# A change to a kernel

A Trainium2 kernel in Tile. Each change is traced through the code before it is run; then its result is given, and at the end why.

## The inputs

From the reference program:

~~~python
D_MODEL = 2048
BATCH = 1
SEQ = 512
DEPTH = 1
PLE_DIM = 256
HG_HEADS = 8
HG_DK = 128
HG_DV = 128
HG_WIDTH = HG_HEADS * HG_DK
HG_CHUNK = 64
MLA_HEADS = 8
MLA_NOPE = 128
MLA_ROPE = 64
MLA_V = 128
MLA_Q_LORA = 512
MLA_KV_LORA = 512
MLA_QK = MLA_NOPE + MLA_ROPE
ROPE_THETA = 10000.0
ATTN_BLOCK = 128
PEER_HEADS = 8
PEER_NKEYS = 128
PEER_N = PEER_NKEYS * PEER_NKEYS
PEER_QDIM = 256
PEER_TOPK = 16
PEER_BLOCK = 128
IN_SIZES = (HG_WIDTH, HG_WIDTH, HG_WIDTH, HG_WIDTH,
            MLA_Q_LORA, MLA_KV_LORA, MLA_ROPE, D_MODEL, D_MODEL)
IN_WIDTH = 4 * HG_WIDTH + MLA_Q_LORA + MLA_KV_LORA + MLA_ROPE + 2 * D_MODEL
NORM_EPS = 1e-6
MASK_VALUE = -1e30
kernel_name = "hybrid_hgrn2_mla_peer_block"
_drawn_inputs = setup_inputs
def setup_inputs(seed: int = 0) -> dict:
    key = jax.random.key(seed)
    ks = jax.random.split(key, 24)
    f32 = jnp.float32
    def nrm(k, shape, scale):
        return jax.random.normal(k, shape, f32) * scale
    def gain(k, shape):
        return 1.0 + 0.05 * jax.random.normal(k, shape, f32)
    L, D = DEPTH, D_MODEL
    return {
        "x": nrm(ks[0], (BATCH, SEQ, D), 1.0),
        "p": nrm(ks[1], (DEPTH, BATCH, SEQ, PLE_DIM), 1.0),
        "positions": jnp.broadcast_to(jnp.arange(SEQ, dtype=jnp.int32), (BATCH, SEQ)),
        "norm_mix": gain(ks[2], (L, D)),
        "w_in": nrm(ks[3], (L, D, IN_WIDTH), D ** -0.5),
        "lb_logits": nrm(ks[4], (DEPTH + 1, HG_WIDTH), 0.5),
        "hg_norm": gain(ks[5], (L, HG_WIDTH)),
        "mla_q_norm": gain(ks[6], (L, MLA_Q_LORA)),
        "mla_kv_norm": gain(ks[7], (L, MLA_KV_LORA)),
        "w_uq": nrm(ks[8], (L, MLA_Q_LORA, MLA_HEADS * MLA_QK), MLA_Q_LORA ** -0.5),
        "w_ukv": nrm(ks[9], (L, MLA_KV_LORA, MLA_HEADS * (MLA_NOPE + MLA_V)), MLA_KV_LORA ** -0.5),
        "w_a": nrm(ks[10], (L, HG_WIDTH, D), HG_WIDTH ** -0.5),
        "w_b": nrm(ks[11], (L, MLA_HEADS * MLA_V, D), (MLA_HEADS * MLA_V) ** -0.5),
        "w_o": nrm(ks[12], (L, D, D), D ** -0.5),
        "norm_ffn": gain(ks[13], (L, D)),
        "peer_wq": nrm(ks[14], (L, D, PEER_HEADS * PEER_QDIM), D ** -0.5),
        "peer_k1": nrm(ks[15], (L, PEER_NKEYS, PEER_QDIM // 2), (PEER_QDIM // 2) ** -0.5),
        "peer_k2": nrm(ks[16], (L, PEER_NKEYS, PEER_QDIM // 2), (PEER_QDIM // 2) ** -0.5),
        "peer_u": nrm(ks[17], (L, PEER_N, D), D ** -0.5),
        "peer_v": nrm(ks[18], (L, PEER_N, D), PEER_HEADS ** -0.5),
        "norm_ple": gain(ks[19], (L, D)),
        "w_pg": nrm(ks[20], (L, D, D), D ** -0.5),
        "w_pe": nrm(ks[21], (L, PLE_DIM, D), PLE_DIM ** -0.5),
        "norm_final": gain(ks[22], (D,)),
    }
def setup_inputs(seed=0):
    import zlib
    import numpy as np
    out = dict(_drawn_inputs(seed))
    spreads = {}
    factors = {'mla_q_norm': 5.445,
     'mla_kv_norm': 4.662,
     'norm_ple': 95.568,
     'hg_norm': 6.267,
     'norm_ffn': 3.33}
    for name, (base, spread) in spreads.items():
        noise = np.random.default_rng([zlib.crc32(name.encode()), seed]).standard_normal(out[name].shape)
        drawn = base * np.exp(spread * noise) if base else spread * noise
        out[name] = __import__('jax').numpy.asarray(drawn.astype(out[name].dtype))
    for name, factor in factors.items():
        out[name] = (out[name] * factor).astype(out[name].dtype)
    return out
~~~

## The kernel

This version passes the check below. Parts that the changes do not touch are left out, as marked.

~~~python
import math
from contextlib import ExitStack
import numpy as np
import concourse.bass as bass
import concourse.tile as tile
from concourse import mybir
from concourse._compat import with_exitstack
F32 = mybir.dt.float32
F32R = mybir.dt.float32r
U32 = mybir.dt.uint32
I32 = mybir.dt.int32
AF = mybir.ActivationFunctionType
OP = mybir.AluOpType
AX = mybir.AxisListType
PSUM = bass.MemoryType.PSUM
DRAM = bass.MemoryType.DRAM
T = 512
D = 2048
KT = 16
NA = 128
NB = T - NA
NJ = 8
RAW, SPLIT = 4, 4
TC = 32
EPS = 1e-6
NEG = -1e30
TWO_PI = 2.0 * math.pi
def _pieces(value, count, bits):
    out, rest = [], value
    for _ in range(count - 1):
        m, e = math.frexp(rest)
        p = math.ldexp(math.floor(m * 2 ** bits), e - bits)
        out.append(p)
        rest -= p
    out.append(float(np.float32(rest)))
    return out
@with_exitstack
def kernel_body(ctx: ExitStack, tc: tile.TileContext, a, dbg=None):
    nc = tc.nc
    dbg = dbg or {}
    V, S, G, TE = nc.vector, nc.scalar, nc.gpsimd, nc.tensor
    def flat(t):
        return t.rearrange("p a b -> p (a b)")
    const = ctx.enter_context(tc.tile_pool(name="const", bufs=1, side="left"))
    ws = ctx.enter_context(tc.tile_pool(name="ws", bufs=1, side="left"))
    tmp = ctx.enter_context(tc.tile_pool(name="tmp", bufs=2, side="left"))
    psA = ctx.enter_context(tc.tile_pool(name="psA", bufs=4, space=PSUM))
    psB = ctx.enter_context(tc.tile_pool(name="psB", bufs=4, space=PSUM))
    dram = ctx.enter_context(tc.tile_pool(name="dram", bufs=1, space=DRAM))
    def acc():
        return psA.tile([128, 512], F32, name="acc")
    def mx():
        return psB.tile([128, 512], F32, name="mx")
    def t2(name="t2", bufs=6):
        return tmp.tile([128, 512], F32, name="t2", bufs=bufs)
    class Ring:
        def __init__(self, pool, n, shape, dt, name):
            self.tiles = [pool.tile(shape, dt, name=f"{name}{i}") for i in range(n)]
            self.at = 0
        def __call__(self):
            t = self.tiles[self.at % len(self.tiles)]
            self.at += 1
            return t
# ... lines 64 to 67 left out
        def __init__(self, src, now=True):
            self.raw, self.parts = [], []
            for h in range(2):
                raw = raws()
                nc.sync.dma_start(raw, src[:, h * 1024:(h + 1) * 1024])
                self.raw.append(raw)
            if now:
                self.split()
        def split(self):
            for raw in self.raw:
                hi, lo = his(), los()
                S.activation(hi, raw, AF.Copy)
                V.tensor_tensor(lo, raw, hi.bitcast(F32), op=OP.subtract)
                self.parts.append((hi, lo))
        def part(self, i, n):
            w = 2048 // n
            h, o = divmod(i * w, 1024)
            hi, lo = self.parts[h]
            return hi[:, o:o + w], lo[:, o:o + w]
    class Ahead:
        def __init__(self, srcs):
            self.srcs = list(srcs)
            self.loaded, self.ready = [], []
            self.load()
            self.load()
            self.split()
        def load(self):
            if self.srcs:
                self.loaded.append(Stream(self.srcs.pop(0), now=False))
        def split(self):
            if self.loaded:
                w = self.loaded.pop(0)
                w.split()
                self.ready.append(w)
        def step(self):
            self.load()
            self.split()
            return self.ready.pop(0)
    def mm3(out, lh, ll, rh, rl, start, stop):
        TE.matmul(out, lhsT=lh, rhs=rh, start=start, stop=False)
        TE.matmul(out, lhsT=lh, rhs=rl, start=False, stop=False)
        TE.matmul(out, lhsT=ll, rhs=rh, start=False, stop=stop)
    def split(hi, lo, src, gain=None):
        if gain is None:
            S.activation(hi, src, AF.Copy)
            V.tensor_tensor(lo, src, hi.bitcast(F32), op=OP.subtract)
        else:
            S.activation(hi, src, AF.Copy, scale=gain)
            V.scalar_tensor_tensor(lo, src, gain, hi.bitcast(F32), op0=OP.mult, op1=OP.subtract)
    def cols_proj(src, xh, xl, kt=KT):
        w = Stream(src)
        ps = acc()
        for k in range(kt):
            mm3(ps, *w.part(k, kt), xh[:, k], xl[:, k], k == 0, k == kt - 1)
        return ps
    def rows_proj(srcs, blocks, before=None):
# ... lines 124 to 136 left out
    def rstd_cols(ss, n, name):
        nb = ss.shape[-1]
        rc = tmp.tile([128, 4], F32, name=name, bufs=1)[:, :nb]
        m = tmp.tile([128, 4], F32, name="rc_m", bufs=1)[:, :nb]
        t = tmp.tile([128, 4], F32, name="rc_t", bufs=1)[:, :nb]
# ... lines 142 to 149 left out
    def sums_over_features(sq):
        ps = mx()
        for b in range(4):
            TE.matmul(ps[:, b:b + 1], lhsT=sq[:, b * 128:(b + 1) * 128], rhs=ones[:, :1],
                      start=True, stop=True)
        return ps[:, :4]
    def rows_of(rc, out):
        nb = rc.shape[-1]
        dg = t2()[:, :nb * 128]
        for b in range(nb):
            V.tensor_scalar(dg[:, b * 128:(b + 1) * 128], ident, rc[:, b:b + 1], None, op0=OP.mult)
        ps = mx()[:, :nb * 128]
        TE.matmul(ps, lhsT=ones, rhs=dg, start=True, stop=True)
        S.activation(out, ps, AF.Copy)
        return out
    class SumSq:
        def __init__(self, acc=None):
            self.acc = tmp.tile([128, T], F32, name="sqacc", bufs=1) if acc is None else acc
            self.n = 0
        def add(self, x):
            if self.n == 0:
                S.activation(self.acc, x, AF.Square)
            else:
                s = t2()
                S.activation(s, x, AF.Square)
                V.tensor_tensor(self.acc, self.acc, s, op=OP.add)
            self.n += 1
    def dump(name, src):
        if name in dbg:
            nc.sync.dma_start(dbg[name], src)
    cst = const.tile([128, 770], F32, name="cst")
# ... lines 181 to 183 left out
    tril = const.tile([128, 128], U32, name="tril")
    gains = const.tile([128, 80], F32, name="gains")
# ... lines 186 to 188 left out
    ones = const.tile([128, 128], F32, name="ones")
    V.memset(ones, 1.0)
    eps = const.tile([128, 1], F32, name="eps")
    V.memset(eps, EPS)
    V.tensor_copy(tril, CM[:, 128:256])
    ga_s = [dram.tile([128, T], F32, name=f"ga{i}") for i in range(16)]
    gb_s = [dram.tile([128, T], F32, name=f"gb{i}") for i in range(16)]
    oa_s = [dram.tile([128, T], F32, name=f"oa{i}") for i in range(8)]
    ob_s = [dram.tile([128, T], F32, name=f"ob{i}") for i in range(8)]
    x1_s = [dram.tile([128, T], F32, name=f"x1s{i}") for i in range(16)]
    sc_s = [dram.tile([128, 2048], F32, name=f"sc{i}") for i in range(4)]
    pe_s = [dram.tile([128, T], F32, name=f"pe{i}") for i in range(16)]
    z_s = dram.tile([128 // NJ, 128, NJ, NB], F32, name="z_s")
    G_s = dram.tile([NB // TC, 128, 128 * TC], F32, name="G_s")
    xpool = tc.alloc_tile_pool(name="xpool", bufs=1, side="right")
    xh = xpool.tile([128, KT, T], F32R, name="xh")
    xl = xpool.tile([128, KT, T], F32R, name="xl")
    def x_chunk(k):
        r = t2()
        nc.sync.dma_start(r, a["xT"][k])
        split(xh[:, k], xl[:, k], r, g_mix[:, k:k + 1])
    xblocks = [(xh[:, :, b * 128:(b + 1) * 128], xl[:, :, b * 128:(b + 1) * 128]) for b in range(4)]
    hg = tc.alloc_tile_pool(name="hg", bufs=1, side="left")
    ss = tmp.tile([128, 4], F32, name="ss", bufs=1)
    ss2 = tmp.tile([128, 2, 4], F32, name="ss2", bufs=1)
    def x_stats():
        for b in range(4):
            for h in range(2):
                xr = raws()
                nc.sync.dma_start(xr, a["x"][b * 128:(b + 1) * 128, h * 1024:(h + 1) * 1024])
                S.activation(xr, xr, AF.Square, accum_out=ss2[:, h, b:b + 1])
        V.tensor_tensor(ss, ss2[:, 0], ss2[:, 1], op=OP.add)
        rc = rstd_cols(ss, D, "rc_mix")
        rr = const.tile([128, T], F32, name="rr_mix")
        rows_of(rc, rr)
        return rc, rr
    def lower_bound(cs):
        lbt = hg.tile([128, 2, 512], F32, name="lbt")
# ... lines 227 to 240 left out
    for i in range(2):
        t = hg.tile([128, 4, 128], F32, name=f"abuf{i}")
# ... lines 243 to 245 left out
    for hh in range(2):
# ... lines 247 to 252 left out
        g_t = hg.tile([128, 4, 512], F32, name="g_t")
        k_t = hg.tile([128, 4, 512], F32, name="k_t")
        v_t = hg.tile([128, 4, 512], F32, name="v_t")
        qT = hg.tile([128, 4, T], F32, name="qT")
        ogT = hg.tile([128, 4, T], F32, name="ogT")
# ... lines 258 to 280 left out
        for h in range(4):
# ... lines 282 to 285 left out
            kT = hg.tile([128, T], F32, name="kT", bufs=4)
# ... lines 287 to 294 left out
        for h in range(4):
            head = hh * 4 + h
            hs = slice(h * 128, (h + 1) * 128)
            e1 = hg.tile([128, 4, 128], F32, name="e1", bufs=2)
            e3 = hg.tile([128, 4, 128], F32, name="e3", bufs=1)
            qe = hg.tile([128, T], F32, name="qe", bufs=1)
            e2 = hg.tile([128, 4, 128], F32, name="e2", bufs=2)
# ... lines 302 to 321 left out
            for n in range(7):
                dS = psB.tile([128, 512], F32, name="mx")
# ... lines 324 to 326 left out
                st = hg.tile([128, 128], F32, name="st", bufs=10)
# ... lines 328 to 354 left out
    def gate_proj(src, dst):
        ps = cols_proj(src, xh, xl)
        t = t2()
        V.tensor_tensor(t, ps, rr_mix, op=OP.mult)
        nc.sync.dma_start(dst, t)
    ml = tc.alloc_tile_pool(name="ml", bufs=1, side="left")
    lat = {}
    for name, src, gain in (("q", "w_mq", g_q), ("kv", "w_mkv", g_kv)):
        ch = ml.tile([128, 4, T], F32R, name=f"ch_{name}")
        cl = ml.tile([128, 4, T], F32R, name=f"cl_{name}")
# ... lines 365 to 372 left out
        rr = ml.tile([128, T], F32, name=f"rr_{name}")
        rows_of(rc, rr)
        lat[name] = (ch, cl, rc, rr)
    cosT = ml.tile([128, T], F32, name="cosT")
    sinT = ml.tile([128, T], F32, name="sinT")
    pos_i = tmp.tile([128, T], I32, name="t2", bufs=6)
# ... lines 379 to 394 left out
    krope = ml.tile([128, T], F32, name="krope")
# ... lines 396 to 411 left out
    for hp in range(4):
        w = Stream(a["w_uq"][hp])
        def lat_cols(c, rh, rl):
            ps = acc()
            s = slice(c * 128, c * 128 + 128)
            for k in range(4):
                hi, lo = w.part(k, 4)
                mm3(ps, hi[:, s], lo[:, s], rh[:, k], rl[:, k], k == 0, k == 3)
            return ps
        qn = ml.tile([128, 2, T], F32, name="qn", bufs=2)
        qr = ml.tile([128, T], F32, name="qr", bufs=2)
        kn = ml.tile([128, 2, T], F32, name="kn", bufs=2)
        vv = ml.tile([128, 4, 256], F32, name="vv", bufs=2)
# ... lines 425 to 446 left out
        for c in range(2):
# ... lines 448 to 450 left out
            for qb in range(4):
# ... lines 452 to 457 left out
                st = tmp.tile([128, 4], F32, name="sm", bufs=4)
# ... lines 459 to 483 left out
    opool = tc.alloc_tile_pool(name="opool", bufs=1, side="right")
    ypool = tc.alloc_tile_pool(name="ypool", bufs=1, side="left")
    oh = opool.tile([128, 16, T], F32R, name="oh")
    ol = opool.tile([128, 16, T], F32R, name="ol")
    for i in range(16):
        r = t2()
        nc.sync.dma_start(r, (oa_s + ob_s)[i])
        split(oh[:, i], ol[:, i], r)
    yh = ypool.tile([128, 16, T], F32R, name="yh")
    yl = ypool.tile([128, 16, T], F32R, name="yl")
    for mt in range(0, 16, 2):
        ps = []
        for src, o in (("w_a", 0), ("w_b", 8)):
            w = Stream(a[src][mt // 2])
            for m in range(2):
                p = acc()
                for k in range(8):
                    mm3(p, *w.part(m * 8 + k, 16), oh[:, o + k], ol[:, o + k], k == 0, k == 7)
                ps.append(p)
        for m in range(2):
            ga, gb = t2(), t2()
            nc.sync.dma_start(ga, ga_s[mt + m])
            nc.sync.dma_start(gb, gb_s[mt + m])
            S.activation(ga, ga, AF.Sigmoid)
            S.activation(gb, gb, AF.Sigmoid)
            V.tensor_tensor(ga, ga, ps[m], op=OP.mult)
            V.tensor_tensor(gb, gb, ps[2 + m], op=OP.mult)
            V.tensor_tensor(ga, ga, gb, op=OP.add)
            split(yh[:, mt + m], yl[:, mt + m], ga)
            dump(f"y{mt + m}", ga)
    opool.release()
    x1pool = tc.alloc_tile_pool(name="x1pool", bufs=1, side="right")
    x1 = x1pool.tile([128, 16, T], F32, name="x1")
    sq = SumSq()
    for mt in range(16):
        r = t2()
        nc.sync.dma_start(r, a["xT"][mt])
        ps = cols_proj(a["w_o"][mt], yh, yl)
        V.tensor_tensor(x1[:, mt], ps, r, op=OP.add)
        sq.add(x1[:, mt])
        nc.sync.dma_start(x1_s[mt], x1[:, mt])
        dump(f"x1{mt}", x1[:, mt])
    ph = x1pool.tile([128, 2, T], F32R, name="ph")
    pl = x1pool.tile([128, 2, T], F32R, name="pl")
    for k in range(2):
        r = t2()
        nc.sync.dma_start(r, a["pT"][k])
        split(ph[:, k], pl[:, k], r)
    for m in range(16):
        if m % 8 == 0:
            w = Stream(a["w_pe"][m // 8])
        pe_ps = mx()
        for k in range(2):
            mm3(pe_ps, *w.part((m % 8) * 2 + k, 16), ph[:, k], pl[:, k], k == 0, k == 1)
        t = t2()
        S.activation(t, pe_ps, AF.Copy)
        nc.sync.dma_start(pe_s[m], t)
    ypool.release()
    hpool = tc.alloc_tile_pool(name="hpool", bufs=1, side="left")
    hBh = hpool.tile([128, 16, NB], F32R, name="hBh")
    hBl = hpool.tile([128, 16, NB], F32R, name="hBl")
    hrow = hpool.tile([128, D], F32, name="hrow")
    rc = rstd_cols(sums_over_features(sq.acc), D, "rc_ffn")
    hApool = tc.alloc_tile_pool(name="hApool", bufs=1, side="left")
    hAh = hApool.tile([128, 16, NA], F32R, name="hAh")
    hAl = hApool.tile([128, 16, NA], F32R, name="hAl")
    rr = rows_of(rc, x1pool.tile([128, T], F32, name="rr_ffn"))
    for c in range(4):
        hT_ps = mx()
        for k in range(4):
            kt = c * 4 + k
            t = t2()
            V.scalar_tensor_tensor(t, x1[:, kt], g_ffn[:, kt:kt + 1], rr, op0=OP.mult, op1=OP.mult)
            split(hAh[:, kt], hAl[:, kt], t[:, :NA])
            split(hBh[:, kt], hBl[:, kt], t[:, NA:])
            TE.transpose(hT_ps[:, k * 128:k * 128 + 128], t[:, :NA], ident)
        S.activation(hrow[:, c * 512:(c + 1) * 512], hT_ps, AF.Copy)
    dump("hrow", hrow)
    x1pool.release()
    gpool = tc.alloc_tile_pool(name="gpool", bufs=1, side="right")
    upool = tc.alloc_tile_pool(name="upool", bufs=1, side="right")
    kk_t = upool.tile([128, 2, 128], F32, name="kk_t")
    nc.scalar.dma_start(kk_t, a["kT"].rearrange("h c k -> c h k"))
    hblocks = [(hAh, hAl)] + [(hBh[:, :, b * 128:(b + 1) * 128], hBl[:, :, b * 128:(b + 1) * 128])
                              for b in range(3)]
    def topk16(val, idx, src, width):
        scr = upool.tile([128, 256], F32, name="scr", bufs=2)
        V.max(val[:, 0:8], src)
        V.max_index(idx[:, 0:8], val[:, 0:8], src)
        V.match_replace(scr[:, :width], val[:, 0:8], src, -3.0e38)
        V.max(val[:, 8:16], scr[:, :width])
        V.max_index(idx[:, 8:16], val[:, 8:16], scr[:, :width])
    scores_A = []
    def topk(b, i1o, i2o, gate):
        t = {}
        def start():
            t["scores"] = upool.tile([128, 16, 128], F32, name="scores")
            if b:
                nc.sync.dma_start(flat(t["scores"]), sc_s[b])
            else:
                scores_A.append(t["scores"])
            for n, shape, dt in (("val", [128, 16, 16], F32), ("idx", [128, 16, 16], U32),
                                 ("idf", [128, 16, 16], F32), ("cv", [128, 8, 16], F32),
                                 ("ci", [128, 8, 16], U32), ("cu", [128, 2, 8, 16], U32),
                                 ("cf", [128, 2, 8, 16], F32), ("sm8", [128, 8], F32)):
                t[n] = upool.tile(shape, dt, name=n)
        def halves(i):
            for k in range(i, i + 2):
                topk16(t["val"][:, k], t["idx"][:, k], t["scores"][:, k], 128)
        def cands(h):
            v4 = t["val"].rearrange("p (h s) k -> p h s k", s=2)
            cand = t2().rearrange("p (h x y) -> p h x y", h=2, x=16)
            for c in range(1):
                V.tensor_tensor(cand[:, c], v4[:, h + c, 0, :, None].to_broadcast([128, 16, 16]),
                                v4[:, h + c, 1, None, :].to_broadcast([128, 16, 16]), op=OP.add)
            for c in range(1):
                topk16(t["cv"][:, h + c], t["ci"][:, h + c], flat(cand[:, c]), 256)
        def decode():
            V.tensor_copy(flat(t["idf"]), flat(t["idx"]))
            V.tensor_scalar(t["cu"][:, 0], t["ci"], 4, None, op0=OP.logical_shift_right)
            V.tensor_scalar(t["cu"][:, 1], t["ci"], 15, None, op0=OP.bitwise_and)
            V.tensor_copy(t["cf"], t["cu"])
        def lookup(s, h0, out):
            i4 = t["idf"].rearrange("p (h s) k -> p h s k", s=2)
            for h in range(h0, h0 + 2):
                eq = t2().rearrange("p (x y) -> p x y", y=16)[:, :16]
                V.tensor_tensor(eq, t["cf"][:, s, h, :, None].to_broadcast([128, 16, 16]),
                                iota[:, None, :16].to_broadcast([128, 16, 16]), op=OP.is_equal)
                V.tensor_tensor(eq, eq, i4[:, h, s, None, :].to_broadcast([128, 16, 16]), op=OP.mult)
                V.tensor_reduce(out[:, h * 16:h * 16 + 16], eq, axis=AX.X, op=OP.add)
        def gates():
            cv = t["cv"]
            g3 = gate.rearrange("p (h k) -> p h k", k=16)
            V.tensor_tensor(g3, cv, cv[:, :, 0:1].to_broadcast([128, 8, 16]), op=OP.subtract)
            S.activation(gate, gate, AF.Exp)
            V.tensor_reduce(t["sm8"], g3, axis=AX.X, op=OP.add)
            V.reciprocal(t["sm8"], t["sm8"])
            V.tensor_tensor(g3, g3, t["sm8"][:, :, None].to_broadcast([128, 8, 16]), op=OP.mult)
        steps = [(0, start)]
        steps += [(2.5, lambda i=i: halves(i)) for i in range(0, 16, 2)]
        steps += [(2.5, lambda h=h: cands(h)) for h in range(8)]
        steps += [(1, decode)]
        steps += [(2, lambda s=s, h=h, o=o: lookup(s, h, o)) for s, o in ((0, i1o), (1, i2o)) for h in (0, 2, 4, 6)]
        steps += [(2, gates)]
        return steps
    gateA = gpool.tile([128, 128], F32, name="gateA")
    eA = gpool.tile([128, 128], U32, name="eA")
    zA = gpool.tile([128, 128], F32, name="zA")
    def prep_A():
        i1 = upool.tile([128, 128], F32, name="i1", bufs=2)
        i2 = upool.tile([128, 128], F32, name="i2", bufs=2)
        def experts():
            V.scalar_tensor_tensor(i1, i1, 128.0, i2, op0=OP.mult, op1=OP.add)
            V.tensor_copy(eA, i1)
            gather(a["peer_u"], 0)
            gather(a["peer_u"], 1)
            dump("eA", eA)
            dump("gateA", gateA)
        return topk(0, i1, i2, gateA) + [(1, experts)]
    rows = Ring(gpool, 2, [128, D], F32, "row")
    in_flight = {}
    def gather(tab, s):
        row = rows()
        G.indirect_dma_start(out=row, out_offset=None, in_=tab,
                             in_offset=bass.IndirectOffsetOnAxis(ap=eA[:, s:s + 1], axis=0))
        in_flight[s] = row
    def dot_u(s):
        row = in_flight.pop(s)
        V.scalar_tensor_tensor(row, row, 1.0, hrow, op0=OP.mult, op1=OP.mult,
                               accum_out=zA[:, s:s + 1])
        if s + 2 < 128:
            gather(a["peer_u"], s + 2)
        else:
            gather(a["peer_v"], s + 2 - 128)
    hkT, nhkT = {}, {}
    after_pe, after_pe_next, hold = [], [], [0]
    def prep_B(b):
        i1 = upool.tile([128, 128], F32, name="i1", bufs=2)
        i2 = upool.tile([128, 128], F32, name="i2", bufs=2)
        gt = upool.tile([128, 128], F32, name="gt", bufs=1)
        def turn():
            hkT[b] = upool.tile([128, 3, 128], F32, name="hkT", bufs=2)
            nhkT[b] = upool.tile([128, 128], F32, name="nhkT", bufs=2)
            def pe():
                ps = mx()
                for n, t in enumerate((i1, i2, gt)):
                    TE.transpose(ps[:, n * 128:n * 128 + 128], t, ident)
                def act():
                    S.activation(flat(hkT[b]), ps[:, :384], AF.Copy)
                    S.activation(nhkT[b], ps[:, :128], AF.Copy, scale=-1.0)
                return act
            after_pe.append(lambda: after_pe_next.append(pe))
            hold[0] = 2
        return topk(b + 1, i1, i2, gt) + [(0, turn)]
    stage = [None]
    def gate_tokens(t0):
        if t0 % TC == 0:
            stage[0] = upool.tile([128, 128, TC], F32, name="stage", bufs=1)
        st = stage[0]
        hot = []
        for i in range(4):
            b, t = divmod(t0 + i, 128)
            l = upool.tile([128, 128], F32, name="ohl", bufs=6)
            r = upool.tile([128, 128], F32, name="ohr", bufs=6)
            S.activation(l, iota, AF.Abs, bias=nhkT[b][:, t:t + 1])
            S.activation(l, l, AF.Relu, scale=-1.0, bias=ones[:, :1])
            V.tensor_scalar(r, iota, hkT[b][:, 1, t:t + 1], hkT[b][:, 2, t:t + 1],
                            op0=OP.is_equal, op1=OP.mult)
            hot.append((l, r))
        def pe():
            ps = mx()
            for i, (l, r) in enumerate(hot):
                TE.matmul(ps[:, i * 128:i * 128 + 128], lhsT=l, rhs=r, start=True, stop=True)
            def act():
                o = t0 % TC
                S.activation(st[:, :, o:o + 4], ps.rearrange("p (t j) -> p j t", t=4), AF.Copy)
                if o == TC - 4:
                    nc.scalar.dma_start(G_s[t0 // TC], flat(st))
            return act
        after_pe.append(pe)
    def merge(*lists):
        order = [((i + 0.5) / len(l), n, i) for n, l in enumerate(lists) for i in range(len(l))]
        return [lists[n][i] for _, n, i in sorted(order)]
    quads = [[(2, lambda t=t: gate_tokens(t)) for t in range(b * 128, (b + 1) * 128, 4)] for b in range(3)]
    first = prep_A()
    work = prep_B(0) + merge(prep_B(1), quads[0]) + merge(prep_B(2), quads[1]) + quads[2]
    total = sum(c for c, _ in work)
    ordered = tc.manual_schedule()
    ordered.__enter__()
    NU = 128
    NGRP = 128 // NJ
    ahead = Ahead([a["wq"][cg, q] for cg in range(4) for q in range(4)] + [a["uT"][j] for j in range(NU)]
                  + [a["vB"][divmod(n, 8)] for n in range(128)] + [a["w_pg"][i] for i in range(16)])
    first.pop(0)[1]()
    def scores_evac(ps):
        qs = []
        for b in range(4):
            q = t2()
            S.activation(q, ps[b], AF.Copy)
            qs.append(q)
        return qs
    def scores_turn(qs):
        out = []
        for q in qs:
            qT_ps = mx()
            for i in range(4):
                s = slice(i * 128, i * 128 + 128)
                TE.transpose(qT_ps[:, s], q[:, s], ident)
            q2 = t2()
            V.tensor_copy(q2, qT_ps)
            out.append(q2)
        return out
    def scores_mul(cg, q2s):
        for b, q2 in enumerate(q2s):
            sc_ps = mx()
            for i in range(4):
                s = slice(i * 128, i * 128 + 128)
                TE.matmul(sc_ps[:, s], lhsT=q2[:, s], rhs=kk_t[:, i % 2], start=True, stop=True)
            if b == 0:
                S.activation(flat(scores_A[0][:, cg * 4:cg * 4 + 4]), sc_ps, AF.Copy)
            else:
                sc = t2()
                S.activation(sc, sc_ps, AF.Copy)
                nc.scalar.dma_start(sc_s[b][:, cg * 512:(cg + 1) * 512], sc)
    by_group = [[first[2 * cg], first[2 * cg + 1], first[8 + 2 * cg], first[9 + 2 * cg]] for cg in range(4)]
    rest = first[16:]
    pending = None
    for cg in range(4):
        ps = [acc() for _ in range(4)]
        for kq in range(4):
            w = ahead.step()
            if kq == 3 and cg:
                for _, f in by_group[cg - 1]:
                    f()
            for k in range(4):
                hi, lo = w.part(k, 4)
                kt = kq * 4 + k
                for b, (bh, bl) in enumerate(hblocks):
                    TE.matmul(ps[b], lhsT=bh[:, kt], rhs=hi, start=kt == 0, stop=False)
                    TE.matmul(ps[b], lhsT=bh[:, kt], rhs=lo, start=False, stop=False)
                    TE.matmul(ps[b], lhsT=bl[:, kt], rhs=hi, start=False, stop=kt == KT - 1)
            if cg and kq == 0:
                pending = scores_turn(pending)
            if cg and kq == 1:
                scores_mul(cg - 1, pending)
        pending = scores_evac(ps)
    hApool.release()
    spent = 0.0
    late = []
    NF = 5
    dots = list(range(128))
    def finish(z, j):
        zg = t2()[:, :NB]
        S.activation(zg, z, AF.Gelu)
        nc.scalar.dma_start(z_s[j // NJ, :, j % NJ], zg)
    upool_open = True
    zts = gts = ahs = als = None
    NQ = 4
    aT, parts_in = {}, {}
    def act_load(grp, q):
        js = slice(q * NQ, (q + 1) * NQ)
        zt, gt = zts(), gts()
        nc.sync.dma_start(zt, z_s[grp, :, js])
        o = (grp * NJ + q * NQ) * TC
        nc.sync.dma_start(gt.rearrange("p t j i -> p t (j i)"),
                          G_s.rearrange("t p x -> p t x")[:, :, o:o + NQ * TC])
        parts_in[grp, q] = (zt, gt)
    def act_mul(grp, j):
        zt, gt = parts_in[grp, j // NQ]
        zj = zt[:, j % NQ].rearrange("p (t i) -> p t i", i=TC)
        V.tensor_tensor(zj, zj, gt[:, :, j % NQ], op=OP.mult)
    def act_split(grp, j):
        zt, _ = parts_in[grp, j // NQ]
        aT[grp, j] = (ahs(), als())
        split(*aT[grp, j], zt[:, j % NQ])
    for j in range(NU):
        cur = ahead.step()
        for f in late:
            f()
        late = []
        if j == 2:
            for _, f in by_group[3]:
                f()
        elif 2 < j < NF:
            for _, f in rest[:5] if j == 3 else rest[5:]:
                f()
        elif j >= NF:
            n = j + 1 - NF
            hold[0] = max(0, hold[0] - 1)
            while work and spent < total * n / (NU - 6 - NF) and not hold[0]:
                c, f = work.pop(0)
                f()
                spent += c
            while dots and 128 - len(dots) < 128 * n / (NU - 1 - NF):
                dot_u(dots.pop(0))
        z = acc()[:, :NB]
        for k in range(KT):
            mm3(z, *cur.part(k, KT), hBh[:, k], hBl[:, k], k == 0, k == KT - 1)
        late.append(lambda z=z, j=j: finish(z, j))
        if j == 0:
            pending = scores_turn(pending)
        if j == 1:
            scores_mul(3, pending)
        todo = after_pe + after_pe_next
        after_pe.clear()
        after_pe_next.clear()
        for f in todo:
            g = f()
            if g:
                late.append(g)
        if not work and upool_open and j >= NU - 4:
            for f in late[1:]:
                f()
            late = late[:1]
            upool.release()
            upool_open = False
            vwA = tc.alloc_tile_pool(name="vwA", bufs=1, side="right")
            zts = Ring(vwA, 2, [128, 4, NB], F32, "zt")
            gts = Ring(vwA, 2, [128, NB // TC, 4, TC], F32, "gt")
            vwB = tc.alloc_tile_pool(name="vwB", bufs=1, side="right")
            ahs = Ring(vwB, NJ, [128, NB], F32R, "ah")
            als = Ring(vwB, NJ, [128, NB], F32R, "al")
            for q in range(NJ // NQ):
                act_load(0, q)
        elif not upool_open:
            for _ in range(4):
                if len(aT) < NJ:
                    q = len(aT)
                    act_mul(0, q)
                    act_split(0, q)
    for f in late:
        f()
    assert not work and not dots and not upool_open
    dump("zA", zA)
    hpool.release()
    V_ = tc.alloc_tile_pool(name="vpool", bufs=1, side="left")
    outA = V_.tile([128, D], F32, name="outA")
    x2 = V_.tile([128, 16, T], F32, name="x2")
    accT = x2[:, :, NA:]
    coef = V_.tile([128, 128], F32, name="coef")
    vwC = tc.alloc_tile_pool(name="vwC", bufs=1, side="left")
    for r, name in ((ahs, "ah"), (als, "al")):
        r.tiles = [r.tiles[(r.at + i) % NJ] for i in range(NJ)]
        r.tiles = r.tiles + [vwC.tile([128, NB], F32R, name=f"{name}x{i}") for i in range(NJ)]
        r.at = NJ
    assert len(aT) == NJ
    def axpy_v(s):
        row = in_flight.pop(s)
        if s == 0:
            V.tensor_scalar(outA, row, coef[:, 0:1], None, op0=OP.mult)
        else:
            V.scalar_tensor_tensor(outA, row, coef[:, s:s + 1], outA, op0=OP.mult, op1=OP.add)
        if s + 2 < 128:
            gather(a["peer_v"], s + 2)
    S.activation(coef, zA, AF.Gelu)
    V.tensor_tensor(coef, coef, gateA, op=OP.mult)
    def add_up(ps, d, first):
        if first:
            S.activation(accT[:, d], ps, AF.Copy)
        else:
            V.tensor_tensor(accT[:, d], accT[:, d], ps, op=OP.add)
    def v_products(cur, grp, half):
        ps = acc()[:, :NB]
        for j in range(NJ):
            mm3(ps, *cur.part(half * NJ + j, 2 * NJ), *aT[grp, j], j == 0, j == NJ - 1)
        return ps
    late = []
    axpys = list(range(128))
    NV = (NGRP - 1) * 8
    for grp in range(NGRP - 1):
        for dp in range(8):
            n = grp * 8 + dp
            if dp % NQ == 0:
                act_load(grp + 1, dp // NQ)
            cur = ahead.step()
            for f in late:
                f()
            late = []
            act_mul(grp + 1, dp)
            while axpys and 128 - len(axpys) < 128 * (n + 1) / NV:
                axpy_v(axpys.pop(0))
            act_split(grp + 1, dp)
            for half in range(2):
                ps = v_products(cur, grp, half)
                f = lambda ps=ps, d=dp * 2 + half, first=grp == 0: add_up(ps, d, first)
                if half:
                    late.append(f)
                else:
                    f()
    assert not axpys
    dump("outA", outA)
    vwB.release()
    vwA.release()
    gpool.release()
    tl = tc.alloc_tile_pool(name="tl", bufs=1, side="right")
    x2h = [tl.tile([128, T], F32R, name=f"x2h{d}") for d in range(16)]
    x2l = [tl.tile([128, T], F32R, name=f"x2l{d}") for d in range(16)]
    sq = SumSq()
    def finish_x2(d, ps, oT, x1t):
        S.activation(x2[:, d, :NA], oT, AF.Copy)
        add_up(ps, d, False)
        V.tensor_tensor(x2[:, d], x2[:, d], x1t, op=OP.add)
        sq.add(x2[:, d])
        split(x2h[d], x2l[d], x2[:, d], g_ple[:, d:d + 1])
        dump(f"x2{d}", x2[:, d])
    for dp in range(8):
        cur = ahead.step()
        for f in late:
            f()
        late = []
        x1t, ps = [], []
        for half in range(2):
            x1t.append(t2())
            nc.sync.dma_start(x1t[-1], x1_s[dp * 2 + half])
        for half in range(2):
            ps.append(v_products(cur, NGRP - 1, half))
        oT = mx()
        for half in range(2):
            d = dp * 2 + half
            TE.transpose(oT[:, half * 128:half * 128 + 128], outA[:, d * 128:(d + 1) * 128], ident)
            late.append(lambda d=d, h=half, ps=ps, oT=oT, x1t=x1t:
                        finish_x2(d, ps[h], oT[:, h * 128:h * 128 + 128], x1t[h]))
    for f in late:
        f()
    late = []
    vwC.release()
    fl = tc.alloc_tile_pool(name="fl", bufs=1, side="left")
    rr_fin = fl.tile([128, T], F32, name="rr_fin")
    sq_fin = SumSq(fl.tile([128, T], F32, name="sq_fin"))
    def gated(mt, ps, pe, s):
        t = t2()
        V.tensor_tensor(t[:, s], ps, rr[:, s], op=OP.mult)
        S.activation(t[:, s], t[:, s], AF.Sigmoid)
        V.tensor_tensor(t[:, s], t[:, s], pe[:, s], op=OP.mult)
        V.tensor_tensor(x2[:, mt, s], x2[:, mt, s], t[:, s], op=OP.add)
    def scaled(mt, s):
        S.activation(x2[:, mt, s], x2[:, mt, s], AF.Copy, scale=g_fin[:, mt:mt + 1])
    def epilogue(mt, ps, pe):
        gated(mt, ps, pe, slice(0, T))
        sq_fin.add(x2[:, mt])
        scaled(mt, slice(0, T))
    for mt in range(16):
        pe = t2()
        nc.sync.dma_start(pe, pe_s[mt])
        cur = ahead.step()
        for f in late:
            f()
        late = []
        if mt < 15:
            ps = acc()
            for k in range(KT):
                mm3(ps, *cur.part(k, KT), x2h[k], x2l[k], k == 0, k == KT - 1)
                if mt == 0 and k == 7:
                    rc = rstd_cols(sums_over_features(sq.acc), D, "rc_ple")
            if mt == 0:
                rr = rows_of(rc, fl.tile([128, T], F32, name="rr_ple"))
            late.append(lambda mt=mt, ps=ps, pe=pe: epilogue(mt, ps, pe))
    H = T // 2
    def last_norm(h, ps, pe):
        s = slice(h * H, h * H + H)
        gated(15, ps, pe, s)
        q = t2()
        S.activation(q[:, s], x2[:, 15, s], AF.Square)
        scaled(15, s)
        sums = mx()
        for b in range(2):
            bs = slice(h * H + b * 128, h * H + b * 128 + 128)
            TE.matmul(sums[:, b:b + 1], lhsT=sq_fin.acc[:, bs], rhs=ones[:, :1], start=True, stop=False)
            TE.matmul(sums[:, b:b + 1], lhsT=q[:, bs], rhs=ones[:, :1], start=False, stop=True)
        rows_of(rstd_cols(sums[:, :2], D, f"rc_fin{h}"), rr_fin[:, s])
        for c in range(4):
            for m in range(4 * c, 4 * c + 4):
                e = G if m % 3 == 2 else V
                e.tensor_tensor(x2[:, m, s], x2[:, m, s], rr_fin[:, s], op=OP.mult)
            nc.sync.dma_start(a["out"].rearrange("m p t -> p m t")[:, 4 * c:4 * c + 4, s], x2[:, 4 * c:4 * c + 4, s])
    halves_ps = []
    for h in range(2):
        ps = acc()[:, :H]
        s = slice(h * H, h * H + H)
        for k in range(KT):
            mm3(ps, *cur.part(k, KT), x2h[k][:, s], x2l[k][:, s], k == 0, k == KT - 1)
        halves_ps.append(ps)
    for h in range(2):
        last_norm(h, halves_ps[h], pe)
    ordered.__exit__(None, None, None)
    fl.release()
    V_.release()
    tl.release()
def _layout(i):
    def arr(n):
        return np.asarray(i[n])
    def cols(w, kt=KT):
        m = w.shape[1] // 128
        return np.ascontiguousarray(w.reshape(kt, 128, m, 128).transpose(2, 1, 0, 3)).reshape(m, 128, kt * 128)
    def rows(w):
        c = w.shape[1] // 512
        return np.ascontiguousarray(
            w.reshape(4, 4, 128, c, 512).transpose(3, 0, 2, 1, 4)).reshape(c, 4, 128, 2048)
    def lat(w):
        return np.ascontiguousarray(w.reshape(4, 128, 512).transpose(1, 0, 2)).reshape(128, 2048)
    def gain(g):
        return np.ascontiguousarray(g.reshape(-1, 128).T)
# ... lines 1026 to 1055 left out
    def pairs(w, kt, n):
        c = cols(w, kt)
        return np.ascontiguousarray(c.reshape(-1, n, 128, kt * 128).transpose(0, 2, 1, 3)).reshape(-1, 128, 2048)
# ... lines 1059 to 1075 left out
    same = (t[:, None] // 64) == (t[None, :] // 64)
# ... lines 1077 to 1088 left out
def kernel(**inputs):
# ... lines 1090 to 1094 left out
    for name, arr in _layout(inputs).items():
        arr = np.ascontiguousarray(arr)
        arrays[f"in_{name}_dram"] = arr
        aps[name] = nc.dram_tensor(f"in_{name}_dram", arr.shape, mybir.dt.from_np(arr.dtype),
                                   kind="ExternalInput").ap()
    aps["out"] = nc.dram_tensor("out_0_dram", (16, 128, T), F32, kind="ExternalOutput").ap()
# ... lines 1101 to 1106 left out
~~~

## The check

Each version is built for the chip and then run in the instruction-level simulator with its race detector on. The run must end, and the outputs must be finite and agree with the reference within bounds. A version can fail by a data race, a semaphore race, a deadlock, NaN or inf, wrong values, a read of memory that it has not written, or a refusal by the build. The simulator fills memory that was never written with NaN and refuses most reads of bytes that still belong to an earlier tile. Tile gives a tile its slot at its first write; tiles of one tag take their slots in the order in which the code first writes them, while other ready work may be reordered; a deadlock over slots is found when the kernel is built. The race detector takes semaphore waits and drains, with what follows from them, as order. Queue order serves between TensorE's matmuls and transposes, except in the row-tile case below; on another engine it does not order a compute instruction's write after an earlier compute instruction's read, whatever the distance. It also counts as data races, when nothing orders them, two engines on one PSUM bank and 32-partition quadrant, reads included; two matmuls from different row tiles of one tiling mode into one bank and quadrant; and two Pool instructions in which different Q7 cores both read or both write the same 16 partitions, the cores being counted from each operand's start partition. A wait on an engine's compute instruction covers its earlier compute instructions. Most reads of SBUF or PSUM bytes last written under another tensor's name are refused, padding included.

## Change 1, to the kernel above

~~~diff
--- before.py
+++ after.py
@@ -683,8 +683,8 @@
         hot = []
         for i in range(4):
             b, t = divmod(t0 + i, 128)
-            l = upool.tile([128, 128], F32, name="ohl", bufs=6)
-            r = upool.tile([128, 128], F32, name="ohr", bufs=6)
+            l = upool.tile([128, 128], F32, name="ohl", bufs=8)
+            r = upool.tile([128, 128], F32, name="ohr", bufs=8)
             S.activation(l, iota, AF.Abs, bias=nhkT[b][:, t:t + 1])
             S.activation(l, l, AF.Relu, scale=-1.0, bias=ones[:, :1])
             V.tensor_scalar(r, iota, hkT[b][:, 1, t:t + 1], hkT[b][:, 2, t:t + 1],
@@ -701,6 +701,8 @@
                     nc.scalar.dma_start(G_s[t0 // TC], flat(st))
             return act
         after_pe.append(pe)
+        if t0 % TC == TC - 4:
+            hold[0] = 2
     def merge(*lists):
         order = [((i + 0.5) / len(l), n, i) for n, l in enumerate(lists) for i in range(len(l))]
         return [lists[n][i] for _, n, i in sorted(order)]
@@ -810,7 +812,7 @@
         elif j >= NF:
             n = j + 1 - NF
             hold[0] = max(0, hold[0] - 1)
-            while work and spent < total * n / (NU - 6 - NF) and not hold[0]:
+            while work and spent < total * n / (NU - 6 - NF) and not hold[0] and len(after_pe) < 2:
                 c, f = work.pop(0)
                 f()
                 spent += c
~~~

### Trace

1. Hunk by hunk.
 - `ohl` and `ohr` go from `bufs=6` to `bufs=8`: two tags of 512 B tiles in `upool`, 2,048 B more per partition.
 - `gate_tokens` sets `hold[0] = 2` when `t0 % TC == TC - 4`, that is on every eighth quad.
 - The work loop also stops once `len(after_pe)` reaches 2. The last two change only which `j` runs which work item, with no new instruction or operand.

2. Does the space still fit? The tightest time has `hApool` and `upool` both open.
 - const: 3,104 + 512 + 320 + 512 + 32 + 2,048 = 6,528.
 - ws: three rings of four 4 KiB tiles, with their lines left out but sized by `RAW, SPLIT = 4, 4` and the 1024-column halves: 49,152.
 - tmp: `t2` 12,288, `sqacc` 2,048, small tiles about 480: 14,816.
 - hpool: 24,576 × 2 + 8,192 = 57,344. hApool: 16,384. gpool: 1,536 + 16,384 = 17,920.
 - upool: kk_t 1,024, scr 2,048, scores 8,192, val/idx/idf 3,072, cv/ci 1,024, cu/cf 2,048, sm8 32, i1/i2 2,048, gt 512, hkT 3,072, nhkT 1,024, stage 16,384, ohl/ohr 8,192 = 48,672.
 - Sum: 210,816. The Trainium skill's SBUF page gives about 208 KiB usable, 212,992 B. About 2,176 B remain. Left-out lines could add small tiles; the printed ones fit.

3. Can the one-hot slots lock? An iteration now appends at most two quads: 8 `ohl` and 8 `ohr` tiles, exactly eight slots. Their matmuls are issued in that iteration by `g = f()` after the `z` products, so the next iteration's first writes wait only on matmuls already issued. Those matmuls need the hot tiles, all written earlier. No cycle is formed.

4. PSUM: each `pe()` takes one `mx()` of four, and its `act` runs from `late` at the next iteration's start. Two quads mean two slots, freed before the next two are written.

5. Could the new hold shorten the one that `turn` needs? `turn` at iteration n appends a lambda. That lambda puts `pe` in `after_pe_next` after the clears, so `pe` runs at n+1 and `act` at the start of n+2. `hold[0]` goes 2, 1 at n+1, 0 at n+2, and `late` runs before the work loop. The new assignment also writes 2, the highest value used, and nothing after `turn` runs in its iteration. `hkT` and `nhkT` are written before the first quad reads them.

6. Does `work` still empty in time? One prep costs 20 + 20 + 1 + 16 + 2 = 59; three give 177. The 96 quads cost 192. Total 369, or 3.154 per iteration over 117. First work is at j = 5, n = 1, target 3.15, two `halves`.
 In the merged parts 32 quads span about 39 iterations, below the cap, so an idle iteration per eighth quad is caught up with prep items.

7. The tail by hand. The merge's end is gates (.946), quad 30 (.953), turn (.982), quad 31 (.984). Quad 30 goes at n = 96 (spent 301 < 302.8). Turn: n = 97, hold. Quad 31 (t0 = 252, 252 % 32 = 28): n = 99, hold again. `quads[2]` begins at n = 101 with spent 305 against target 318.5, so the cap binds.
 Two per iteration: n = 101–104 gives 8, 105 idle, 106–109 gives 16, 110 idle, 111–114 gives 24, 115 idle, 116–119 gives 32. Before the last pair at 114, spent is 349 < 359.5, so pace does not bind. Work is empty at n = 119, j = 123.

8. Closing. At j = 124 the last `act` and the last `G_s` store run from `late`; then `not work and upool_open and j >= NU - 4` holds, `upool` is released and `act_load` runs. j = 125 and 126 each do four splits, so `aT` has 8 entries. A close at j = 125 would still suffice, leaving an iteration of slack. The asserts on `work`, `upool_open` and `len(aT) == NJ` hold. `dots` drain by their own rule, unchanged.

9. Is `stage`, with one slot, still ordered? A chunk's last `act` issues `nc.scalar.dma_start(G_s[t0 // TC], flat(st))` before the next chunk's first evacuation, in code order. The next stage tile waits for that store through Tile's release. The idle iteration only adds distance. `act_load` reads `G_s` after all 12 stores, a tracked DRAM dependency.

10. Values: quads keep their order, operands and destinations `st[:, :, o:o + 4]`. Gathers and dots are untouched.

11. Weighing. The riskiest new thing is the delay of the work list, closed by step 7's finish at j = 123 against the latest close at 125. The space margin is second and only partly visible. No fault found; the forecast is a pass.

Verdict before the run: it passes the check (chance of passing: 83 in 100).

### Result

The version passed the check.

## Why change 1 passed

A near version deadlocked:

~~~text
DeadlockException: Deadlock detected!
Tile ohr_19624 (needed by I-19627, InstTensorScalarPtr from kernel.py::690) is waiting for a slot of tag 'ohr' (without tag= or offset=, a tile's tag is its name) of pool 'upool' (bufs=6); all of that tag's slots are held by ohr_19594, ohr_19599, ohr_19604, ohr_19609, ohr_19614, ohr_19619.
Tile mx_19726 (needed by I-19727, InstMatmult from kernel.py::696) is waiting for a slot of tag 'mx' (without tag= or offset=, a tile's tag is its name) of pool 'psB' (bufs=4); all of that tag's slots are held by mx_19706, mx_19711, mx_19716, mx_19721.
[cut]
~~~

From that version to this one:

~~~diff
--- before.py
+++ after.py
@@ -684,6 +684,6 @@
         for i in range(4):
             b, t = divmod(t0 + i, 128)
-            l = upool.tile([128, 128], F32, name="ohl", bufs=6)
-            r = upool.tile([128, 128], F32, name="ohr", bufs=6)
+            l = upool.tile([128, 128], F32, name="ohl", bufs=8)
+            r = upool.tile([128, 128], F32, name="ohr", bufs=8)
             S.activation(l, iota, AF.Abs, bias=nhkT[b][:, t:t + 1])
             S.activation(l, l, AF.Relu, scale=-1.0, bias=ones[:, :1])
@@ -813,5 +813,5 @@
             n = j + 1 - NF
             hold[0] = max(0, hold[0] - 1)
-            while work and spent < total * n / (NU - 6 - NF) and not hold[0]:
+            while work and spent < total * n / (NU - 6 - NF) and not hold[0] and len(after_pe) < 2:
                 c, f = work.pop(0)
                 f()
~~~

The weak place is the catch-up after two holds. After `turn` (n = 97) and quad 31 (n = 99), the pace allows 369·101/117 = 318.5 at n = 101 against 305 spent. Without the cap, seven quads would run in that one iteration.

The near version's message fits this. Back from `mx_19706`, 48 matmuls and `acc()` take 49 ids. The dot rule gives one dot at n = 101 (106 done, after 105 at n = 100); with four ids left for it and its gather, a list of 28 tiles at five ids each would start at `ohr_19514`. Then `ohr_19594` is tile 17, the first of quad 5, and `mx_19726` is quad 5's bank. Four banks are held until `act` runs from the next iteration's `late`. That `act` stands behind later one-hot writes, and those need tiles that quad 5's matmuls would release.

`len(after_pe) < 2` limits an iteration to two quads: eight tiles in eight slots and two of four banks. The deciding rule comes from the code and the message: the one-hot tiles of an iteration may exceed its slots only by those that matmuls free before any delayed `act`.

The printed passing kernel has a burst of five at n = 99: 20 tiles, against 16 consumed through four banks plus six slots. Whether the cap alone suffices at `bufs=6` is not run.

On a chip. No chip run of this version is shown, and a pass in the simulator leaves that open.

The trace in hindsight. Steps 3, 4 and 7 decided it: eight tiles, two banks, and work empty at n = 119. Recounted: 177 + 192 = 369; before the last pair 305 + 44 = 349 against 359.5; n = 119 is j = 123; eight splits at j = 125 and 126. The space sum of 210,816 B adds up, but step 2 rested on a guess for the `ws` rings and the small tiles; the pass settles that the build found space. Step 3 did not spell out that a delayed `act` closes the cycle once banks run out; step 4's two banks cover it.

To carry over. When a hold is added to a paced work list whose PSUM evacuations run an iteration later, count the largest catch-up burst after consecutive holds, and test its tiles against the slots plus what the free PSUM banks let the matmuls release.
